# A change to a kernel

A Trainium2 kernel in raw Bass. Each change is traced through the code before it is run; then its result is given, and at the end why.

## The inputs

From the reference program:

~~~python
D_MODEL = 1024
BATCH = 1
SEQ = 1024
DEPTH = 1
DEC_BATCH = 8
DEC_SEQ = 16
PAST_LEN = 256
CHUNK = 64
HEAD_DIM = 64
D_MIX = D_MODEL
D_FOX = D_MIX // 4
H_FOX = D_FOX // HEAD_DIM
D_BAND = D_MIX // 4
H_BAND = D_BAND // HEAD_DIM
D_LRU = D_MIX // 2
LRU_BLOCKS = 8
LRU_BW = D_LRU // LRU_BLOCKS
LRU_CONV = 4
RGLRU_C = 8.0
BAND_PREV = 8
BAND_LEN = (BAND_PREV + 1) * CHUNK
BAND_KEEP = BAND_PREV * CHUNK
REL_CLIP = 128
N_REL = REL_CLIP + CHUNK
D_FF = 3 * D_MODEL
FFN_CONV = 3
FOX_QBLOCK = 128
RMS_EPS = 1e-6
NEG_INF = -1e30
ATTN_SCALE = HEAD_DIM ** -0.5
SPLIT_SIZES = (D_FOX, D_FOX, D_FOX, H_FOX, D_LRU, D_LRU, D_BAND, D_BAND, D_BAND)
N_IN = 3 * D_FOX + H_FOX + 2 * D_LRU + 3 * D_BAND
kernel_name = 'hybrid_streaming_encoder_step'
~~~

The reference program's inputs, by name, type and shape:

~~~text
x_prompt: float32 [1, 1024, 1024]
x_sample: float32 [8, 16, 1024]
cache_fox_k: float32 [1, 8, 256, 4, 64]
cache_fox_v: float32 [1, 8, 256, 4, 64]
cache_fox_logf: float32 [1, 8, 256, 4]
cache_band_k: float32 [1, 8, 256, 4, 64]
cache_band_v: float32 [1, 8, 256, 4, 64]
state_lru_h: float32 [1, 8, 512]
state_lru_conv: float32 [1, 8, 3, 512]
state_ffn_conv: float32 [1, 8, 2, 3072]
norm_g: float32 [1, 4, 1024]
w_in: float32 [1, 1024, 2564]
b_forget: float32 [1, 4]
lru_conv_w: float32 [1, 4, 512]
lru_conv_b: float32 [1, 512]
lru_wa: float32 [1, 8, 64, 64]
lru_ba: float32 [1, 512]
lru_wx: float32 [1, 8, 64, 64]
lru_bx: float32 [1, 512]
lru_lambda: float32 [1, 512]
rel_bias: float32 [1, 4, 192]
w_out: float32 [1, 1024, 1024]
w_up: float32 [1, 1024, 6144]
ffn_conv_w: float32 [1, 3, 3072]
ffn_conv_b: float32 [1, 3072]
w_down: float32 [1, 3072, 1024]
~~~

## The kernel

This version passes the check below. Parts that the changes do not touch are left out, as marked.

~~~python
# ... lines 1 to 3 stand in the diff
F32 = mybir.dt.float32
F32R = mybir.dt.float32r
BF16 = mybir.dt.bfloat16
ALU = mybir.AluOpType
ACT = mybir.ActivationFunctionType
AX = mybir.AxisListType
P = 128
D = 1024
KD = D // P
SEQ = 1024
NPT = SEQ // P
NS, TS = 8, 16
T = SEQ + NS * TS
NT = T // P
CW = T // 3
PAST = 256
CHUNK, HD = 64, 64
H = 4
DH = H * HD
DL = 512
LT = DL // P
# ... lines 25 to 36 left out
LH = LCONV - 1
LPAD = LH + SEQ + NS * (LH + TS)
LW = LPAD - LH
FH = FCONV - 1
FPAD = FH + SEQ + NS * (FH + TS)
FW = FPAD - FH
C_FQ, C_FK, C_FV, C_FA = 0, DH, 2 * DH, 3 * DH
C_X = 3 * DH + H
C_Y = C_X + DL
C_BQ = C_Y + DL
C_BK, C_BV = C_BQ + DH, C_BQ + 2 * DH
UNITS = [("x", C_X), ("x", C_X + 256), ("y", C_Y), ("y", C_Y + 256), ("fk", C_FK), ("fv", C_FV),
# ... lines 49 to 72 stand in the diff
    def prompt(kind, order):
        return [unit((kind, 2 * hp, q), (kind, 2 * hp + 1, q)) for q in order for hp in range(H // 2)]
    def pairs_of(kind):
        return [unit((kind, 2 * u), (kind, 2 * u + 1)) for u in range(2)]
    def with_turns(turns, units):
        mixed = [x for p, turn in enumerate(turns) for x in (turn, units[p])]
# ... lines 79 to 85 left out
STEPS = attention_steps()
NSTEP = len(STEPS)
NUNIT = NSTEP // 2
REAL = [n for n, st in enumerate(STEPS) if st[0][0] != "k"]
COUNT = {n: r for r, n in enumerate(REAL)}
NREAL = len(REAL)
NOUT = NREAL // 2
KEY_TURNS = [n for n, st in enumerate(STEPS) if st[0] == "kt"]
# ... lines 94 to 101 left out
def key_blocks(step):
    if step[0] == "pf":
        return 0, step[2] + 1
    first = max(0, step[2] - 4)
# ... lines 106 to 113 stand in the diff
                lot = [(kind + "_p", t0, np_, 0)]
            else:
                lot = [(kind + "_scr", t0, 3, 0)]
                if tg == 1:
                    lot.append((kind + "_p", 4, 2, 1))
                if tg == 2:
                    lot.append((kind + "_p", 6, 2, 0))
            if tg == 2:
                lot.append((kind + "_s", 8, 1, 2))
            lots.append(lot)
    return lots
STORES = stage_stores()
def stores_until(slot, s):
    return sum(len(STORES[q]) for q in range(s + 1) if q % 2 == slot)
def bank_of(q):
    return (6 + q) % 8
class Chain:
    def __init__(self, eng, sem):
        self.eng, self.sem, self.base, self.n = eng, sem, 0, 0
    def __call__(self, ins):
        self.n += 1
        ins.then_inc(self.sem, 1)
        self.eng.wait_ge(self.sem, self.base + self.n)
def encoder_step(nc, i, o):
    with ExitStack() as ctx:
        def sb(name, shape, dt=F32, stack=ctx):
            return stack.enter_context(nc.sbuf_tensor(name, shape, dt))
        def sem(name):
            return ctx.enter_context(nc.semaphore(name))
# ... lines 143 to 147 left out
        lru_state = sb("lru_state", [P, LT, 36])
        stat = sb("stat", [P, 320])
        logf = sb("logf", [P, NT, H])
        with ExitStack() as s:
            act_hi = sb("act_hi", [P, KD, T], F32R, s)
            act_lo = sb("act_lo", [P, KD, T], F32R, s)
        with ExitStack() as s:
            kt_f = sb("kt_f", [P, 2, T], F32, s)
            kt_b = sb("kt_b", [P, 2, T], F32, s)
            v_f = sb("v_f", [P, NT, DH], F32, s)
            v_b = sb("v_b", [P, NT, DH], F32, s)
            cache_v = sb("cache_v", [P, NS, 2, DH], F32, s)
# ... lines 160 to 163 left out
        with ExitStack() as s:
            x1_back = sb("x1_back", [P, NT, D], F32, s)
            ffn_rows = sb("ffn_rows", [18, DFF], F32, s)
# ... lines 167 to 172 stand in the diff
            cache_k_low = sb("cache_k_low", [P, NS // 2, 2, DH], F32, s)
# ... lines 174 to 181 stand in the diff
            square0 = sb("square0", [P, D], F32, s)
            chan_rows = sb("chan_rows", [P, 6, P], F32, s)
        with ExitStack() as s:
            f_acc = sb("f_acc", [P, NT, D], F32, s)
            f_hi = sb("f_hi", [P, FG, T], F32R, s)
            f_lo = sb("f_lo", [P, FG, T], F32R, s)
# ... lines 188 to 190 left out
        mix = sb("mix", [P, KD, T])
        with ExitStack() as s:
            gate_w = sb("gate_w", [P, 2, LT, P], F32, s)
            xpad = sb("xpad", [P, LPAD], F32, s)
            xconv = sb("xconv", [P, LW], F32, s)
# ... lines 196 to 204 stand in the diff
            k_rows = sb("k_rows", [P, NT, DH], F32, s)
            fox_mask_s = sb("fox_mask_s", [P, SK], F32, s)
            band_bias_s = sb("band_bias_s", [P, SK], F32, s)
            upper = sb("upper", [P, SK], F32, s)
            cache_logf = sb("cache_logf", [P, 2 * NS, H], F32, s)
        with ExitStack() as s:
            wx_hi = sb("wx_hi", [P, 2048], F32R, s)
            wx_lo = sb("wx_lo", [P, 2048], F32R, s)
# ... lines 213 to 219 stand in the diff
        state_rows = probs_t[:, 1, 512:1024]
        PS = ctx.enter_context(nc.psum_tensor("PS", [P, 8, 512], F32))
        x1_dram = nc.dram_tensor("x1_scratch", [T, D], F32, kind="Internal").ap()
        cum_dram = nc.dram_tensor("cum_scratch", [H, SEQ], F32, kind="Internal").ap()
        rel_dram = nc.dram_tensor("rel_scratch", [P, H * 384], F32, kind="Internal")
        kv_dram = {k + "_scr": nc.dram_tensor(k + "_scratch", [T, DH], F32, kind="Internal").ap() for k in ("bk", "bv")}
        kv_out = {}
        for kind, name in (("fk", "fox_k"), ("fv", "fox_v"), ("bk", "band_k"), ("bv", "band_v")):
# ... lines 228 to 233 left out
        w_in = i["w_in"][0]
# ... lines 235 to 241 left out
        def lru_const(k, j):
            return chan[:, 0, k * LT + j:k * LT + j + 1]
        lam = chan[:, 0, 7 * LT:8 * LT]
        h0 = chan[:, 0, 32:64].rearrange("p (b j) -> p b j", j=LT)
        lru_hist = chan[:, 2, 0:96].rearrange("p (b k j) -> p b k j", k=LH, j=LT)
# ... lines 247 to 269 left out
        rms_ready = sem("rms_ready")
        hi_ready = sem("hi_ready")
        lo_ready = sem("lo_ready")
# ... lines 273 to 280 stand in the diff
        conv_ready = sem("conv_ready")
        decay_ready = sem("decay_ready")
        root_ready = sem("root_ready")
        lru_done = sem("lru_done")
        lam_exp = sem("lam_exp")
# ... lines 286 to 295 stand in the diff
        logf_ready = sem("logf_ready")
        logf_turned = sem("logf_turned")
        cum_ready = sem("cum_ready")
# ... lines 299 to 351 left out
        R_OUT = 2 * NU
# ... lines 353 to 358 left out
        def ring(r, tiles, spare):
            assert COUNT[FIRST["pb"]] % 4 == 0
            s = r % 4
            if r < COUNT[FIRST["pb"]]:
                return (tiles[:, 0, :], tiles[:, 1, :], raw[:, spare, :], gains[:, spare, :])[s]
# ... lines 364 to 368 left out
        def probs_t_of(r):
            return ring(r, probs_t, 1)
        def turned_x(t):
            b0 = 6 - 2 * (t % 2)
            return PS[:, b0:b0 + 2, :].rearrange("p b (k c) -> p (b k) c", c=P)
        block = ctx.enter_context(nc.Block())
        @block.sync
        def _(sp):
            for t in range(3):
                sp.dma_start(x_in[:, t, :], rows_of(xp, xs, t)).then_inc(x_loaded[t], 16)
                if t == 0:
                    sp.dma_start(gains[:, 0, :], i["norm_g"][0, 0:1, :].to_broadcast([P, D]))\
                      .then_inc(gain_loaded, 16)
            def load_half(r, dst, src):
                if r >= 2:
                    sp.wait_ge(w_lo_ready, r - 1)
                sp.dma_start(dst, src).then_inc(raw_loaded[r % 2], 16)
# ... lines 386 to 393 stand in the diff
                sp.wait_ge(y_ready, t - 2)
# ... lines 395 to 403 stand in the diff
                if q == 0:
                    sp.wait_ge(probs_turned, COUNT[LAST["sf"]] + 1)
                    sp.wait_ge(att_out, outputs_until(LAST["sf"]))
                load_half(r, raw[:, r % 2, :].rearrange("p (k c) -> p k c", k=2),
                          w_out[k0 * P:(k0 + 2) * P, h * 512:(h + 1) * 512].rearrange("(k p) c -> p k c", p=P))
            sp.wait_ge(probs_turned, NREAL)
            sp.wait_ge(att_out, NOUT)
            for g in range(2):
                sp.dma_start(gains[:, g, :], i["norm_g"][0, 1 + g:2 + g, :].to_broadcast([P, D]))\
                  .then_inc(gain2_loaded, 16)
            def load_group_half(g, r0, k):
                sp.wait_ge(w_lo_ready, r0 + k - 1)
                if k < 2 * FG:
                    sp.dma_start(raw[:, k % 2, :].rearrange("p (k c) -> p k c", k=KD),
                                 w_up[:, bass.ds(g * (FG * P) + (k % 2 * DFF + k // 2 * P), P)]
                                 .rearrange("(k p) c -> p k c", p=P)).then_inc(raw_loaded[k % 2], 16)
                else:
                    sp.dma_start(raw[:, k % 2, :], w_down[bass.ds(g * (FG * P) + (k - 2 * FG) * P, P), :])\
# ... lines 422 to 424 left out
            for t in range(NT):
                if t == 0:
                    sp.wait_ge(att_out_used, NOUT)
                else:
                    sp.wait_ge(x1_ready, t)
                sp.dma_start(x_res[:, :], rows_of(xp, xs, t)).then_inc(res_loaded, 16)
            for k in range(2, 6):
                load_group_half(0, R_FFN, k)
            with sp.Fori(1, NG) as g:
                for k in range(6):
                    load_group_half(g, g * 6 + R_FFN, k)
            sp.wait_ge(y2_ready, NT)
            sp.dma_start(gains[:, 0, :], i["norm_g"][0, 3:4, :].to_broadcast([P, D])).then_inc(gain3_loaded, 16)
            sp.wait_ge(x1_stored, 16 * NT)
            sp.wait_ge(val_done, FT)
            sp.dma_start(x1_back[:, :, :], x1_dram.rearrange("(c p) d -> p c d", p=P)).then_inc(x1_loaded, 16)
            for t in range(NT):
                sp.wait_ge(y_final, t + 1)
                sp.dma_start(rows_of(yp, ys, t), f_acc[:, t, :]).then_inc(y_stored, 16)
            sp.wait_ge(y_stored, 16 * NT)
        @block.gpsimd
        def _(pool):
# ... lines 447 to 476 left out
            for s, lot in enumerate(STORES):
                pool.wait_ge(out_used, KV_OUTS[s] + 1)
                for name, t0, n, c in lot:
                    dst = kv_dram.get(name)
                    if dst is None:
                        dst = kv_out[name]
                    row0 = t0 - (4 if name in ("bk_p", "bv_p") else 0)
                    row0 = 0 if name.endswith("_s") else row0
                    pool.dma_start(tile_rows(dst, row0, n), stage[:, s % 2, c:c + n, :])\
                        .then_inc(stage_stored[s % 2], 16)
            last = len(STORES) - 1
            for q in range(2):
                pool.wait_ge(stage_stored[q], 16 * stores_until(q, last))
            pool.wait_ge(lru_done, LT)
# ... lines 491 to 509 left out
            pool.dma_start(o["fox_logf_s"].rearrange("l b s h -> (l b s) h"), logf[:, NPT, :]).then_inc(stored, 16)
# ... lines 511 to 513 left out
            pool.wait_ge(out_done, last_output(NU - 2) + 1)
            pool.dma_start(cum_b[:, :, :], cum_dram.rearrange("(a h) c -> a h c", a=1).to_broadcast([P, H, SEQ]))\
                .then_inc(cum_loaded, 16)
            pool.wait_ge(out_done, NO)
# ... lines 518 to 542 left out
            def load_cache_k(name):
                src = i[name][0].rearrange("b (k p) h d -> p b k (h d)", p=P)
                for half, dst in enumerate((cache_k_low, cache_k_high)):
                    pool.dma_start(dst[:, :, :, :], src[:, 4 * half:4 * half + 4]).then_inc(cache_k_loaded, 16)
            def load_cache_v(name):
                src = i[name][0].rearrange("b (k p) h d -> p b k (h d)", p=P)
                for half in range(2):
                    pool.dma_start(cache_v[:, 4 * half:4 * half + 4, :, :], src[:, 4 * half:4 * half + 4])\
# ... lines 551 to 566 left out
            for t in range(NT):
                pool.wait_ge(f_normed, t + 1)
                pool.tensor_tensor(f_acc[:, t, :], f_acc[:, t, :], x1_back[:, t, :], ALU.add).then_inc(y_final, 1)
# ... lines 570 to 574 left out
        def _(act):
            step = Chain(act, act_step)
            def norm_hi(t):
                act.wait_ge(x_turned, t + 1)
# ... lines 579 to 587 stand in the diff
                act.wait_ge(x_loaded[t % 3], 16 * (t // 3 + 1))
                step(act.activation(square0[:, :], x_in[:, t % 3, :], ACT.Square,
                                    accum_out=stat[:, SS0 + t:SS0 + t + 1]))
                act.activation(stat[:, RM0 + t:RM0 + t + 1], stat[:, SS0 + t:SS0 + t + 1], ACT.Sqrt,
# ... lines 592 to 594 left out
                if t in FIRST_SPLITS:
                    split_unit_half(0, FIRST_SPLITS.index(t))
            norm_hi(NT - 1)
            def split_unit(u):
                if u >= 3:
                    act.wait_ge(out_done, last_output(u - 3) + 1)
                for half in range(2):
# ... lines 602 to 610 stand in the diff
                    act.wait_ge(out_done, n + 1)
                    act.activation(mix[:, MIX_OF_X[j], :].rearrange("p (b c) -> p b c", b=3), banks[:, :, 0:CW],
                                   ACT.Copy).then_inc(out_used, 1)
                    if j == 0:
                        act.wait_ge(chan_turned, 1)
                        act.activation(chan[:, 0:4, :].rearrange("p s c -> p (s c)"), PS[:, 6, :], ACT.Copy)\
                           .then_inc(chan_ready, 1)
                        act.activation(chan[:, 4:6, :].rearrange("p s c -> p (s c)"), PS[:, 7, 0:256], ACT.Copy)\
                           .then_inc(chan_ready, 1)
                        act.wait_ge(lam_exp, 1)
                        act.activation(stat[:, TMP + LT:TMP + 2 * LT], stat[:, TMP:TMP + LT], ACT.Exp, scale=-1.0)\
                           .then_inc(lam_exp_ready, 1)
                elif kind == "y":
                    act.wait_ge(out_done, n + 1)
                    act.activation(mix[:, 2 + j, :].rearrange("p (b c) -> p b c", b=3), banks[:, :, 0:CW],
                                   ACT.Gelu_apprx_tanh).then_inc(out_used, 1)
                elif kind in ("gate_r", "gate_i"):
                    if kind == "gate_r" and j >= 1:
                        act.wait_ge(lru_done, j)
                    act.wait_ge(out_done, n + 1)
                    if kind == "gate_r" and j == 0:
                        act.wait_ge(chan_ready, 2)
                    g = 0 if kind == "gate_r" else 1
                    act.activation((gate_r, gate_i)[g][:, :].rearrange("p (b c) -> p b c", b=3),
                                   banks[:, :, 0:LW // 3], ACT.Sigmoid, bias=lru_const(5 + g, j)).then_inc(out_used, 1)
                    if g:
                        act.wait_ge(out_used, n + 1)
                        if j == 0:
                            act.wait_ge(lam_ready, 2)
                        step(act.activation(xpad[:, 0:LW], gate_r[:, :], ACT.Tanh, scale=stat[:, SP4 + j:SP4 + j + 1]))
                        act.activation(gate_r[:, :], gate_r[:, :], ACT.Exp, scale=stat[:, SP8 + j:SP8 + j + 1])\
# ... lines 642 to 652 stand in the diff
                    act.activation(mix[:, (0 if kind == "fq" else 6) + j, :].rearrange("p (b c) -> p b c", b=3),
                                   banks[:, :, 0:CW], ACT.Copy, scale=QS).then_inc(out_used, 1)
                    if kind == "fq" and j == 0:
                        act.wait_ge(state_turned, 1)
                        act.activation(state_rows[0:36, :], PS[0:36, 7, :], ACT.Copy).then_inc(rows_ready, 1)
# ... lines 658 to 670 stand in the diff
            def turned_back(r):
                n = REAL[r]
                act.wait_ge(probs_turned, r + 1)
                if r >= 4:
# ... lines 675 to 677 left out
                if r == 2:
                    act.wait_ge(w_lo_ready, 2 * NU)
                w = 3 * P if STEPS[n][0][0] == "s" else widths(n)
                act.activation(probs_t_of(r)[:, 0:w], PS[:, 4:6, :].rearrange("p b c -> p (b c)")[:, 0:w], ACT.Copy)\
# ... lines 682 to 688 left out
            def out_split(q):
                if q == 0:
                    act.wait_ge(att_out, outputs_until(LAST["sb"]))
                split_hi(R_OUT + q, w_hi[:, q // 2, (q % 2) * 1024:(q % 2 + 1) * 1024])
            assert not is_real(0) and not is_real(1)
            for m in range(NUNIT):
# ... lines 695 to 702 left out
                if m in OUT_SPLITS:
                    out_split(OUT_SPLITS.index(m))
            act.wait_ge(att_out_used, NOUT)
            def mix_hi(t):
                act.activation(act_hi[:, :, t * P:(t + 1) * P], mix[:, :, t * P:(t + 1) * P], ACT.Copy)\
                   .then_inc(hi_ready, 1)
            mix_hi(0)
            for q in (6, 7):
                split_hi(R_OUT + q, wx_hi[:, (q - 6) * 1024:(q - 5) * 1024])
            for t in range(1, MIX_AHEAD):
                mix_hi(t)
            def split_group_half(q, k):
                act.wait_ge(raw_loaded[k % 2], q)
                act.activation(w_hi[:, k // 2, (k % 2) * 1024:(k % 2 + 1) * 1024], raw[:, k % 2, :], ACT.Copy)\
                   .then_inc(w_hi_ready, 1)
            def landed(g, k):
                return (g * 3 + (R_FFN // 2 + k // 2 + 1)) * 16
            def h2_half(t):
                act.wait_ge(y2_turned, t + 1)
                act.activation(act_hi[:, :, t * P:(t + 1) * P],
                               PS[:, 4:6, :].rearrange("p b (k c) -> p (b k) c", c=P), ACT.Copy).then_inc(h2_hi, 1)
# ... lines 724 to 749 left out
            def ffn_tile(j, c):
# ... lines 751 to 753 left out
                act.activation(gate_pad[:, FH:FH + 2 * CW].rearrange("p (b c) -> p b c", b=2), PS[:, 0:2, 0:CW],
                               ACT.Copy)
                act.activation(gate_pad[:, FH + 2 * CW:FH + SEQ], PS[:, 2, 0:SEQ - 2 * CW], ACT.Copy)
                act.activation(gate_pad[:, FH + SEQ:].rearrange("p (b c) -> p b c", b=NS)[:, :, FH:],
                               PS[:, 2, SEQ - 2 * CW:CW].rearrange("p (b c) -> p b c", b=NS), ACT.Copy)\
# ... lines 759 to 761 left out
            def ffn_hi(j, c):
                act.wait_ge(f_ready, j + 1)
                act.activation(f_hi[:, c, :], gate_pad[:, FH:FH + T], ACT.Copy).then_inc(f_hi_ready, 1)
            def ffn_group(g, more):
                for c in range(FG):
                    ffn_tile(g * FG + c, c)
                    ffn_hi(g * FG + c, c)
                    if more:
                        act.wait_ge(val_done, g * FG + (c + 1))
                        for half in range(2):
                            split_group_half(landed(g + 1, 2 * c + half), 2 * c + half)
# ... lines 773 to 779 left out
            def state_rows_out(c):
                act.wait_ge(ffn_turned, c + 1)
                act.activation(ffn_rows[:, c * 512:(c + 1) * 512], PS[0:18, bank_of(8 + c), :], ACT.Copy)\
# ... lines 783 to 793 left out
        def _(dve):
            step = Chain(dve, dve_step)
            def subtract(out, a, hi):
                return dve.tensor_tensor(out, a, hi.bitcast(F32), ALU.subtract)
            def softplus_of_minus(out, z, e, n, tmp):
                q, q2, s = (stat[:, tmp + k * n:tmp + (k + 1) * n] for k in range(3))
                step(dve.tensor_scalar(q, e, 2.0, None, ALU.add))
# ... lines 801 to 804 left out
                for k in (15, 13, 11, 9, 7, 5, 3):
                    step(dve.scalar_tensor_tensor(s, s, 1.0 / k, q2, ALU.add, ALU.mult))
                step(dve.scalar_tensor_tensor(s, s, 1.0, q, ALU.add, ALU.mult))
                step(dve.tensor_scalar(q, z, -1.0, 0.0, ALU.mult, ALU.max))
                return dve.scalar_tensor_tensor(out, s, 2.0, q, ALU.mult, ALU.add)
            def norm_lo(t):
                dve.wait_ge(hi_ready, t + 1)
                cols = slice(t * P, (t + 1) * P)
# ... lines 813 to 822 stand in the diff
                dve.wait_ge(rms_ready, t + 1)
                step(dve.reciprocal(stat[:, RR0 + t:RR0 + t + 1], stat[:, RM0 + t:RM0 + t + 1]))
                if t >= 2:
# ... lines 826 to 830 left out
                if t in FIRST_SPLITS:
                    split_unit_half(0, FIRST_SPLITS.index(t))
            norm_lo(NT - 1)
            def split_unit(u):
                for half in range(2):
                    split_unit_half(u, half)
            pitch = LH + TS
            def lru_conv(j):
                x = mix[:, MIX_OF_X[j], :]
                dve.wait_ge(out_used, OUTS.index(("x", j // 2, j)) + 1)
# ... lines 841 to 843 left out
                news = x[:, SEQ:T].rearrange("p (b c) -> p b c", b=NS)
# ... lines 845 to 848 left out
                step(dve.tensor_scalar(xconv[:, :], xpad[:, 0:LW], lru_const(0, j), lru_const(4, j), ALU.mult, ALU.add))
                for k in range(1, LCONV):
                    ins = dve.scalar_tensor_tensor(xconv[:, :], xpad[:, k:k + LW], lru_const(k, j), xconv[:, :],
                                                   ALU.mult, ALU.add)
                    if k < LCONV - 1:
                        step(ins)
                ins.then_inc(conv_ready, 1)
            def lru_scan(j):
                dve.wait_ge(decay_ready, j + 1)
                step(dve.tensor_tensor(gate_i[:, :], gate_i[:, :], xconv[:, :], ALU.mult))
                step(dve.scalar_tensor_tensor(gate_i[:, :], gate_r[:, :], 1.0, gate_i[:, :], ALU.add, ALU.mult))
                dve.wait_ge(root_ready, j + 1)
                step(dve.tensor_tensor(gate_i[:, :], gate_i[:, :], xpad[:, 0:LW], ALU.mult))
                starts = slice(SEQ + LH - 1, SEQ + LH - 1 + pitch * (NS - 1) + 1, pitch)
                dve.memset(gate_r[:, starts], 0.0)
                step(dve.tensor_copy(gate_i[:, starts], h0[:, :, j]))
                step(dve.tensor_tensor_scan(xconv[:, :], gate_r[:, :], gate_i[:, :], 0.0, ALU.mult, ALU.add))
                first = SEQ + LH
                y = mix[:, 2 + j, :]
                dve.wait_ge(out_used, OUTS.index(("y", 2 + j // 2, j)) + 1)
                dve.tensor_tensor(y[:, 0:SEQ], y[:, 0:SEQ], xconv[:, 0:SEQ], ALU.mult)
                ys_ = y[:, SEQ:T].rearrange("p (b c) -> p b c", b=NS)
                last = first + (NS - 1) * pitch
                dve.tensor_tensor(ys_[:, 0:NS - 1, :], ys_[:, 0:NS - 1, :],
                                  xconv[:, first:last].rearrange("p (b c) -> p b c", c=pitch)[:, :, 0:TS], ALU.mult)
                dve.tensor_tensor(ys_[:, NS - 1, :], ys_[:, NS - 1, :], xconv[:, last:last + TS], ALU.mult)
                dve.tensor_copy(lru_state[:, j, 0:1], xconv[:, SEQ - 1:SEQ])
# ... lines 876 to 883 stand in the diff
            step(softplus_of_minus(stat[:, SP4:SP4 + LT], lam, stat[:, TMP + LT:TMP + 2 * LT], LT, TMP + 2 * LT))
            dve.tensor_scalar(stat[:, SP8:SP8 + LT], stat[:, SP4:SP4 + LT], -8.0, None, ALU.mult).then_inc(lam_ready, 1)
            dve.wait_ge(lam_ready, 1)
            dve.tensor_scalar(stat[:, SP4:SP4 + LT], stat[:, SP4:SP4 + LT], 4.0, None, ALU.mult).then_inc(lam_ready, 1)
            lru_conv(0)
            split_unit(3)
            split_unit(4)
            for j in range(LT):
                lru_scan(j)
                if j < LT - 1:
                    split_unit(5 + j)
                    lru_conv(j + 1)
            for u in range(8, NU):
# ... lines 897 to 906 stand in the diff
            dve.tensor_scalar(logf[:, :, :].rearrange("p t h -> p (t h)"), az, -1.0, None, ALU.mult)\
               .then_inc(logf_ready, 1)
            step(dve.memset(one_rows, 1.0))
            dve.wait_ge(logf_turned, 1)
            dve.tensor_tensor_scan(cum_rows, one_rows, PS[0:H, 6:8, :].rearrange("p b c -> p (b c)"), 0.0,
                                   ALU.mult, ALU.add).then_inc(cum_ready, 1)
            def spread_queries(tile0):
                dve.wait_ge(q_blocks_zero, 1)
                for h in range(H):
                    t, rows = h // 2, slice(64 * (h % 2), 64 * (h % 2) + 64)
                    last = dve.tensor_copy(q_blocks[rows, :, t, TS * h:TS * (h + 1)],
                                           mix[rows, tile0 + t, SEQ:T].rearrange("p (b c) -> p b c", b=NS))
                last.then_inc(q_blocks_ready, 1)
            def new_frames_mask():
# ... lines 921 to 926 left out
                step(dve.tensor_reduce(fox_mask_s[:, PAST:SK], future.rearrange("p g c -> p c g"), AX.X, ALU.add))
            def forget_rows():
                blk = stat[:, BLK:BLK + NS]
                new = logf[:, NPT, :].rearrange("p (h a) -> p h a", a=1).to_broadcast([P, H, TS])
# ... lines 931 to 952 left out
            def take_scores(n):
# ... lines 954 to 960 left out
                if st[0][0] == "k":
                    kt = kt_f if st[0] == "kf" else kt_b
                    cols, w = (slice(0, SEQ), SEQ) if st[1] < 2 else (slice(SEQ, T), P)
                    dve.tensor_copy(kt[:, st[1] % 2, cols], src[:, 0:w]).then_inc(scores_used, 1)
# ... lines 965 to 983 left out
            def normalise(r):
# ... lines 985 to 990 left out
                if st[0][0] == "s":
                    for b2 in range(2):
                        rows, c0 = slice(64 * b2, 64 * b2 + 64), 512 + TS * (2 * st[1] + b2)
# ... lines 994 to 999 left out
            def take_output(v):
                st, bank = STEPS[REAL[2 * v]], 6 + v % 2
                dve.wait_ge(att_out, v + 1)
                if st[0][0] == "s":
                    tile0 = 0 if st[0] == "sf" else 6
                    c0 = SEQ + 2 * TS * st[1]
# ... lines 1006 to 1018 left out
            for m in range(NUNIT):
# ... lines 1020 to 1037 left out
                if m in OUT_SPLITS:
                    q = OUT_SPLITS.index(m)
                    cols = slice((q % 2) * 1024, (q % 2 + 1) * 1024)
                    split_lo(R_OUT + q, w_hi[:, q // 2, cols], w_lo[:, q // 2, cols])
            take_output(NOUT - 1)
            def mix_lo(t):
                cols = slice(t * P, (t + 1) * P)
                dve.wait_ge(hi_ready, NT + t + 1)
                subtract(act_lo[:, :, cols], mix[:, :, cols], act_hi[:, :, cols]).then_inc(lo_ready, 1)
            mix_lo(0)
            for q in (6, 7):
                half = slice((q - 6) * 1024, (q - 5) * 1024)
# ... lines 1050 to 1053 left out
            def split_group_half(r, k):
                cols = slice((k % 2) * 1024, (k % 2 + 1) * 1024)
                dve.wait_ge(w_hi_ready, r + 1)
                subtract(w_lo[:, k // 2, cols], raw[:, k % 2, :], w_hi[:, k // 2, cols]).then_inc(w_lo_ready, 1)
            def h2_lo_half(t):
                cols = slice(t * P, (t + 1) * P)
# ... lines 1060 to 1062 left out
            for t in range(NT):
# ... lines 1064 to 1075 left out
                dve.tensor_tensor(x1[:, :], x1[:, :], x_res[:, :], ALU.add).then_inc(x1_ready, 1)
# ... lines 1077 to 1091 left out
            def ffn_tile(j, c):
# ... lines 1093 to 1103 left out
                dve.scalar_tensor_tensor(gate_conv[:, :], gate_pad[:, 2:2 + FW], ffn_const[:, bass.ds(j + 2 * FT, 1)],
                                         gate_conv[:, :], ALU.mult, ALU.add).then_inc(fconv_ready, 1)
# ... lines 1106 to 1111 left out
                first = SEQ + FH
# ... lines 1113 to 1116 left out
                dve.tensor_tensor(gate_pad[:, FH + T - TS:FH + T], PS[:, 5, CW - TS:CW],
                                  gate_conv[:, FW - TS:FW], ALU.mult).then_inc(f_ready, 1)
                dve.wait_ge(f_hi_ready, j + 1)
                subtract(f_lo[:, c, :], gate_pad[:, FH:FH + T], f_hi[:, c, :]).then_inc(f_lo_ready, 1)
            def add_output(g, q):
                dve.wait_ge(down_done, g * 18 + (q + 1))
                acc = f_acc[:, q // 2, (q % 2) * 512:(q % 2 + 1) * 512]
                dve.tensor_tensor(acc, acc, PS[:, bank_of(q), :], ALU.add).then_inc(added, 1)
            def ffn_tiles(g, more):
                for c in range(FG):
                    ffn_tile(g * FG + c, c)
                    if more:
                        for half in range(2):
                            split_group_half(g * 6 + (R_FFN + 6 + 2 * c + half), 2 * c + half)
# ... lines 1131 to 1156 left out
        def _(pe):
            bank_cols = lambda b, w: PS[:, b, 0:w]
            def turn(out, in_, rows=P):
                return pe.transpose(out, in_, ident[0:rows, 0:rows])
            acts = (act_hi, act_lo)
            def channels_out(banks, w, width=P, chunks=range(3)):
                for n, (wp, ap) in enumerate(((0, 0), (0, 1), (1, 0))):
                    for k in range(KD):
                        for c in chunks:
                            last = pe.matmul(PS[0:width, banks + c, 0:CW], w(wp, k),
                                             acts[ap][:, k, c * CW:(c + 1) * CW],
                                             start=(n == 0 and k == 0), stop=(n == 2 and k == KD - 1))
                return last
            pe.wait_ge(consts_ready, 2)
            def turn_x(t):
                pe.wait_ge(y_ready, t + 1)
                if t >= 2:
                    pe.wait_ge(lo_ready, t - 1)
                for k in range(KD):
                    last = turn(turned_x(t)[:, k, :], y_in[:, t % 2, k * P:(k + 1) * P])
                last.then_inc(x_turned, 1)
# ... lines 1178 to 1184 stand in the diff
            for t in range(4):
                turn_x(t)
            first_output(0, 0, False)
# ... lines 1188 to 1198 left out
            pe.wait_ge(chan_loaded, 16 * 12)
            for s in range(6):
                last = turn(PS[:, 6 + s // 4, (s % 4) * P:(s % 4 + 1) * P], chan_rows[:, s, :])
# ... lines 1202 to 1208 stand in the diff
                b0 = 3 * (n % 2)
                if n >= 2:
                    pe.wait_ge(out_used, n - 1)
# ... lines 1212 to 1218 stand in the diff
                    for m, (ap, wp) in enumerate(((0, 0), (0, 1), (1, 0))):
# ... lines 1220 to 1243 stand in the diff
                if (kind, j) == ("fq", 1):
                    pe.wait_ge(rows_ready, 1)
                    pe.wait_ge(logf_ready, 1)
                    for t in range(NPT):
                        last = turn(PS[0:H, 6 + t // 4, (t % 4) * P:(t % 4 + 1) * P], logf[:, t, :])
                    last.then_inc(logf_turned, 1)
            def turn_keys(n):
# ... lines 1251 to 1259 left out
                if st[0] == "kt":
                    cached = cache_k_low if st[1] < 2 else cache_k_high
                    for b2 in range(2):
                        for t in range(2):
                            for k in range(2):
                                c0 = (2 * t + k) * P
                                last = turn(PS[:, 2 * s + b2, c0:c0 + P],
                                            cached[:, 2 * (st[1] % 2) + b2, k, t * P:(t + 1) * P])
                else:
                    t = st[1] % 2
                    for b, c in enumerate(range(NPT) if st[1] < 2 else [NPT]):
                        last = turn(PS[:, 2 * s + b // 4, (b % 4) * P:(b % 4 + 1) * P],
                                    k_rows[:, c, t * P:(t + 1) * P])
                last.then_inc(scores_ready, 1)
            def prompt_scores(m):
# ... lines 1275 to 1277 left out
                k0, nk = key_blocks(STEPS[2 * m])
# ... lines 1279 to 1285 left out
                for b, n_b in chunks:
                    masked = fox and b == len(chunks) - 1
                    c0 = (k0 + 4 * b) * P
                    for s in range(2):
                        rows = slice(64 * s, 64 * s + 64)
                        last = pe.matmul(PS[:, 2 * s + b, 0:n_b * P], mix[rows, tile, q * P:(q + 1) * P],
                                         kt[rows, t, c0:c0 + n_b * P], start=not masked, stop=True,
# ... lines 1293 to 1295 left out
            def sample_scores(n):
# ... lines 1297 to 1318 left out
                for t in range(2):
                    for b2 in range(2):
                        b = 2 * p + b2
                        c0 = SEQ + TS * b
# ... lines 1323 to 1355 left out
            def values(v):
# ... lines 1357 to 1370 left out
                if st[0][0] == "p":
                    vals = v_f if st[0] == "pf" else v_b
                    k0, nk = key_blocks(st)
# ... lines 1374 to 1379 left out
                else:
                    new = v_f if st[0] == "sf" else v_b
                    for s in range(2):
                        turned = probs_t_of(2 * v + s)
                        for t in range(2):
                            for b2 in range(2):
                                b = 2 * (st[1] + s) + b2
                                c0 = 256 * s + (2 * t + b2) * 64
# ... lines 1388 to 1393 left out
            pe.wait_ge(out_used, NO)
# ... lines 1395 to 1419 left out
            pe.wait_ge(w_lo_ready, R_OUT + 4)
            for t in range(NT):
# ... lines 1422 to 1424 left out
                for h in range(2):
                    if t == 0 and h == 1:
                        pe.wait_ge(w_lo_ready, R_OUT + 8)
# ... lines 1428 to 1441 left out
            pe.wait_ge(w_lo_ready, R_FFN + 1)
# ... lines 1443 to 1445 left out
            pe.wait_ge(w_lo_ready, R_FFN + 2)
# ... lines 1447 to 1450 left out
            def down(g, q, ks):
                t, cols = q // 2, slice((q % 2) * 512, (q % 2 + 1) * 512)
# ... lines 1453 to 1464 left out
            def ffn_group(g, tiles, is_last):
                for c in tiles:
                    j = g * FG + c
                    for half in range(2):
                        pe.wait_ge(w_lo_ready, g * 6 + (R_FFN + 2 * c + half + 1))
                        if c == 0:
                            pe.wait_ge(added, g * 18 + (13, 16)[half])
                        else:
                            pe.wait_ge((gate_evac, f_ready)[half], j)
                        up_product(c, half, range(3)).then_inc((gate_done, val_done)[half], 1)
                pe.wait_ge(w_lo_ready, g * 6 + (R_FFN + 6))
# ... lines 1476 to 1513 left out
def kernel(**inputs):
# ... lines 1515 to 1518 left out
    arrays, ins, outs = {}, {}, {}
    for name in _NAMES:
        a = np.ascontiguousarray(inputs[name])
        arrays[f"in_{name}"] = a
        ins[name] = nc.dram_tensor(f"in_{name}", a.shape, mybir.dt.from_np(a.dtype), kind="ExternalInput").ap()
    for name, shape in _OUTPUTS:
        outs[name] = nc.dram_tensor(f"out_{name}", shape, F32, kind="ExternalOutput").ap()
# ... lines 1526 to 1528 left out
~~~

## The check

Each version is built for the chip and then run in the instruction-level simulator with its race detector on. The run must end, and the outputs must be finite and agree with the reference within bounds. A version can fail by a data race, a semaphore race, a deadlock, NaN or inf, wrong values, a read of memory that it has not written, or a refusal by the build. The simulator fills memory that was never written with NaN and refuses most reads of bytes that still belong to an earlier tile. The race detector takes semaphore waits and drains, with what follows from them, as order. Queue order serves between TensorE's matmuls and transposes, except in the row-tile case below; on another engine it does not order a compute instruction's write after an earlier compute instruction's read, whatever the distance. It also counts as data races, when nothing orders them, two engines on one PSUM bank and 32-partition quadrant, reads included; two matmuls from different row tiles of one tiling mode into one bank and quadrant; and two Pool instructions in which different Q7 cores both read or both write the same 16 partitions, the cores being counted from each operand's start partition. A wait on an engine's compute instruction covers its earlier compute instructions. Most reads of SBUF or PSUM bytes last written under another tensor's name are refused, padding included.

## Change 1, to the kernel above

~~~diff
--- before.py
+++ after.py
@@ -1,3 +1,4 @@
+import itertools
 from contextlib import ExitStack
 import concourse.bass as bass
 from concourse import mybir
@@ -49,24 +50,31 @@
          ("bk", C_BK), ("bv", C_BV), ("fq", C_FQ), ("bq", C_BQ)]
 KV = ("fk", "fv", "bk", "bv")
 NU = len(UNITS)
+FV = 5
+FVW = DH + H
+def unit_half(w, u, half):
+    n = KD // 2 * (FVW if u == FV else DH)
+    return w[:, 2048 * (u % 3) + half * n:2048 * (u % 3) + (half + 1) * n]
+def unit_of(w, u):
+    width = FVW if u == FV else DH
+    return w[:, 2048 * (u % 3):2048 * (u % 3) + KD * width].rearrange("p (k c) -> p k c", k=KD)
 MIX_OF_X = [0, 1, 6, 7]
 def projection_outputs():
     outs = []
     for u, (kind, _) in enumerate(UNITS):
         first = {"x": 2 * u, "y": 2 * (u - 2)}.get(kind, 0)
-        outs += [(kind, u, first + c) for c in range(3 if kind in KV else 2)]
+        if kind != "bk":
+            outs += [(kind, u, first + c) for c in range(3 if kind in KV else 2)]
     for j, after in enumerate(GATES_AFTER):
         at = outs.index(after) + 1
         outs[at:at] = [("gate_r", None, j), ("gate_i", None, j)]
-    at = outs.index(("bv", 7, 2)) + 1
-    outs[at:at] = [("fa", None, 0)]
     return outs
 GATES_AFTER = [("y", 2, 0), ("y", 3, 3), ("fk", 4, 2), ("fv", 5, 2)]
 OUTS = projection_outputs()
 NO = len(OUTS)
-KV_OUTS = [n for n, out in enumerate(OUTS) if out[0] in KV]
+KV_OUTS = [n for n, out in enumerate(OUTS) if out[0] in KV for _ in range(2 if out[0] == "bv" else 1)]
 def last_output(u):
-    return max(n for n, o in enumerate(OUTS) if o[1] == u)
+    return max(n for n, o in enumerate(OUTS) if o[1] == (7 if u == 6 else u))
 def attention_steps():
     def unit(a, b):
         return [a, b]
@@ -106,8 +114,8 @@
     return first, step[2] - first + 1
 def stage_stores():
     lots = []
-    for kind in KV:
-        for tg in range(3):
+    for kinds in (("fk",), ("fv",), ("bk", "bv")):
+        for tg, kind in itertools.product(range(3), kinds):
             t0 = 3 * tg
             np_ = 3 if tg < 2 else 2
             if kind[0] == "f":
@@ -167,6 +175,10 @@
             square3 = sb("square3", [P, D], F32, s)
         sb("region_a", [P, 2 * KD * T])
         with ExitStack() as s:
+            w_hi_all = sb("w_hi_all", [P, 3 * 2048 + 32], F32R, s)
+            sb("w_gap", [P, 96], F32, s)
+            w_lo_all = sb("w_lo_all", [P, 3 * 2048 + 32], F32R, s)
+        with ExitStack() as s:
             w_hi = sb("w_hi", [P, 3, 2048], F32R, s)
             w_lo = sb("w_lo", [P, 3, 2048], F32R, s)
         with ExitStack() as s:
@@ -174,8 +186,11 @@
             cum_b = sb("cum_b", [P, H, SEQ], F32, s)
             kt_s = sb("kt_s", [P, NS, 2, PAST], F32, s)
             cache_k_high = sb("cache_k_high", [P, NS // 2, 2, DH], F32, s)
-        sb("region_w", [P, 2 * 3 * 2048])
-        raw = sb("raw", [P, 2, 1024])
+        sb("region_w", [P, 2 * 3 * 2048 + 224])
+        raw_all = sb("raw", [P, 2 * 1040])
+        raw = raw_all[:, 16:16 + 2048].rearrange("p (s c) -> p s c", s=2)
+        def raw_half(r):
+            return raw_all[:, 1040 * (r % 2):1040 * (r % 2 + 1)] if r // 2 == FV else raw[:, r % 2, :]
         with ExitStack() as s:
             x_in = sb("x_in", [P, 3, D], F32, s)
             y_in = sb("y_in", [P, 2, D], F32, s)
@@ -196,9 +211,6 @@
             gate_r = sb("gate_r", [P, LW], F32, s)
             gate_i = sb("gate_i", [P, LW], F32, s)
             stage = sb("stage", [P, 2, 3, DH], F32, s)
-            fa_raw = sb("fa_raw", [P, KD, H], F32, s)
-            fa_hi = sb("fa_hi", [P, KD, H], F32R, s)
-            fa_lo = sb("fa_lo", [P, KD, H], F32R, s)
         with ExitStack() as s:
             probs = sb("probs", [P, 2, 1024], F32, s)
             probs_t = sb("probs_t", [P, 2, 1024], F32, s)
@@ -213,7 +225,6 @@
             x_res = sb("x_res", [P, D], F32, s)
             x1 = sb("x1", [P, D], F32, s)
             y2 = sb("y2", [P, D], F32, s)
-        fa_rows = probs_t[0:H, :, :].rearrange("p a b -> p (a b)")[:, 0:T]
         cum_rows = probs[0:H, 0, 0:SEQ]
         one_rows = probs[0:H, 1, 0:SEQ]
         rel_rows = k_rows[:, 0:6, :].rearrange("p a b -> p (a b)").rearrange("p (h c) -> p h c", h=H)
@@ -273,8 +284,6 @@
         raw_loaded = [sem("raw_loaded0"), sem("raw_loaded1")]
         w_hi_ready = sem("w_hi_ready")
         w_lo_ready = sem("w_lo_ready")
-        fa_loaded = sem("fa_loaded")
-        fa_split = sem("fa_split")
         gate_w_loaded = sem("gate_w_loaded")
         out_done = sem("out_done")
         out_used = sem("out_used")
@@ -286,10 +295,8 @@
         lam_ready = sem("lam_ready")
         stage_stored = [sem("stage_stored0"), sem("stage_stored1")]
         att_tables = sem("att_tables")
-        fa_turned = sem("fa_turned")
         fa_arg_ready = sem("fa_arg_ready")
         fa_exp_ready = sem("fa_exp_ready")
-        fa_ready = sem("fa_ready")
         eps_ready = sem("eps_ready")
         lam_exp_ready = sem("lam_exp_ready")
         y_stored = sem("y_stored")
@@ -386,8 +393,9 @@
             def load_in(r):
                 c0 = UNITS[r // 2][1]
                 k0 = 4 * (r % 2)
-                load_half(r, raw[:, r % 2, :].rearrange("p (k c) -> p k c", k=4),
-                          w_in[k0 * P:(k0 + 4) * P, c0:c0 + 256].rearrange("(k p) c -> p k c", p=P))
+                width = FVW if r // 2 == FV else DH
+                load_half(r, raw_half(r).rearrange("p (k c) -> p k c", k=4),
+                          w_in[k0 * P:(k0 + 4) * P, c0:c0 + width].rearrange("(k p) c -> p k c", p=P))
             load_in(0)
             load_in(1)
             for t in range(3, NT):
@@ -395,9 +403,6 @@
                 sp.dma_start(x_in[:, t % 3, :], rows_of(xp, xs, t)).then_inc(x_loaded[t % 3], 16)
             for r in range(2, 2 * NU):
                 load_in(r)
-                if r == 4:
-                    sp.dma_start(fa_raw[:, :, :], w_in[:, C_FA:C_FA + H].rearrange("(k p) c -> p k c", p=P))\
-                      .then_inc(fa_loaded, 16)
             for q in range(8):
                 r = R_OUT + q
                 h, k0 = q // 4, 2 * (q % 4)
@@ -579,9 +584,9 @@
                 act.activation(act_hi[:, :, t * P:(t + 1) * P], turned_x(t), ACT.Copy).then_inc(hi_ready, 1)
             def split_hi(r, dst):
                 act.wait_ge(raw_loaded[r % 2], 16 * (r // 2 + 1))
-                act.activation(dst, raw[:, r % 2, :], ACT.Copy).then_inc(w_hi_ready, 1)
+                act.activation(dst, raw_half(r), ACT.Copy).then_inc(w_hi_ready, 1)
             def split_unit_half(u, half):
-                split_hi(2 * u + half, w_hi[:, u % 3, half * 1024:(half + 1) * 1024])
+                split_hi(2 * u + half, unit_half(w_hi_all, u, half))
             act.wait_ge(eps_ready, 1)
             act.activation(stat[:, TMP:TMP + 1], stat[:, EPSC:EPSC + 1], ACT.Sqrt)
             for t in range(NT):
@@ -602,9 +607,7 @@
                     split_unit_half(u, half)
             for u in range(1, 3):
                 split_unit(u)
-            act.wait_ge(fa_loaded, 16)
-            act.activation(fa_hi[:, :, :], fa_raw[:, :, :], ACT.Copy).then_inc(fa_split, 1)
-            staged = 0
+            staged, pending = 0, []
             for n, (kind, u, j) in enumerate(OUTS):
                 banks = PS[:, 3 * (n % 2):3 * (n % 2) + 3, :]
                 if kind == "x":
@@ -642,11 +645,15 @@
                            .then_inc(decay_ready, 1)
                         act.activation(xpad[:, 0:LW], xpad[:, 0:LW], ACT.Sqrt).then_inc(root_ready, 1)
                 elif kind in KV:
-                    if staged >= 2:
-                        act.wait_ge(stage_stored[staged % 2], 16 * stores_until(staged % 2, staged - 2))
                     act.wait_ge(out_done, n + 1)
-                    act.activation(stage[:, staged % 2, :, :], banks[:, :, 0:DH], ACT.Copy).then_inc(out_used, 1)
-                    staged += 1
+                    for part in range(2 if kind == "bv" else 1):
+                        if staged >= 2:
+                            act.wait_ge(stage_stored[staged % 2], 16 * stores_until(staged % 2, staged - 2))
+                        ins = act.activation(stage[:, staged % 2, :, :], banks[:, :, DH * part:DH * (part + 1)], ACT.Copy)
+                        staged += 1
+                    if kind == "fv":
+                        ins = act.activation(logf[:, 3 * j:3 * j + 3, :], banks[:, :, DH:FVW], ACT.Copy)
+                    ins.then_inc(out_used, 1)
                 elif kind in ("fq", "bq"):
                     act.wait_ge(conv_ready, LT)
                     act.wait_ge(out_done, n + 1)
@@ -658,13 +665,13 @@
                         act.wait_ge(fa_arg_ready, 1)
                         act.activation(stat[:, TMP + 72:TMP + 108], stat[:, TMP + 36:TMP + 72], ACT.Exp, scale=-1.0)\
                            .then_inc(fa_exp_ready, 1)
-                elif kind == "fa":
-                    act.wait_ge(lru_done, LT)
-                    act.wait_ge(out_done, n + 1)
-                    act.activation(fa_rows.rearrange("p (b c) -> p b c", b=3), banks[0:H, :, 0:CW], ACT.Copy)\
-                       .then_inc(out_used, 1)
-                if u is not None and n == last_output(u) and u + 3 < NU:
-                    split_unit(u + 3)
+                for v in ((6, 7) if u == 7 else (u,)):
+                    if v is not None and n == last_output(v) and v + 3 < NU:
+                        pending.append(v + 3)
+                if n + 1 == NO or OUTS[n + 1][0] not in ("gate_r", "gate_i"):
+                    for v in pending:
+                        split_unit(v)
+                    pending = []
             def widths(n):
                 st = STEPS[n]
                 return SK if st[0][0] == "s" else P * key_blocks(st)[1]
@@ -813,10 +820,9 @@
                 subtract(act_lo[:, :, cols], turned_x(t), act_hi[:, :, cols]).then_inc(lo_ready, 1)
             def split_lo(r, hi, lo):
                 dve.wait_ge(w_hi_ready, r + 1)
-                subtract(lo, raw[:, r % 2, :], hi).then_inc(w_lo_ready, 1)
+                subtract(lo, raw_half(r), hi).then_inc(w_lo_ready, 1)
             def split_unit_half(u, half):
-                cols = slice(half * 1024, (half + 1) * 1024)
-                split_lo(2 * u + half, w_hi[:, u % 3, cols], w_lo[:, u % 3, cols])
+                split_lo(2 * u + half, unit_half(w_hi_all, u, half), unit_half(w_lo_all, u, half))
             dve.memset(stat[:, EPSC:EPSC + 1], EPS).then_inc(eps_ready, 1)
             dve.wait_ge(gain_loaded, 16)
             for t in range(NT):
@@ -876,8 +882,6 @@
                 dve.tensor_copy(lru_state[:, j, 1:9], xconv[:, first + TS - 1:last + TS:pitch]).then_inc(lru_done, 1)
             for u in range(1, 3):
                 split_unit(u)
-            dve.wait_ge(fa_split, 1)
-            subtract(fa_lo[:, :, :], fa_raw[:, :, :], fa_hi[:, :, :]).then_inc(fa_ready, 1)
             dve.wait_ge(chan_ready, 2)
             dve.scalar_tensor_tensor(stat[:, TMP:TMP + LT], lam, -1.0, lam, ALU.mult, ALU.max).then_inc(lam_exp, 1)
             dve.wait_ge(lam_exp_ready, 1)
@@ -897,10 +901,10 @@
                 split_unit(u)
             z, az, e = (stat[:, TMP + 36 * k:TMP + 36 * (k + 1)] for k in range(3))
             dve.wait_ge(bf_loaded, 16)
-            dve.wait_ge(fa_turned, 1)
+            dve.wait_ge(out_used, OUTS.index(("fv", FV, 2)) + 1)
             bf = stat[:, BF_:BF_ + H].rearrange("p (a h) -> p a h", a=1).to_broadcast([P, NT, H])
             step(dve.tensor_tensor(z.rearrange("p (t h) -> p t h", h=H),
-                                   PS[:, 6, 0:NT * H].rearrange("p (t h) -> p t h", h=H), bf, ALU.add))
+                                   logf[:, :, :], bf, ALU.add))
             dve.scalar_tensor_tensor(az, z, -1.0, z, ALU.mult, ALU.max).then_inc(fa_arg_ready, 1)
             dve.wait_ge(fa_exp_ready, 1)
             step(softplus_of_minus(az, z, e, 36, TMP + 36 * 3))
@@ -1178,7 +1182,7 @@
             def first_output(j, c, last):
                 pe.wait_ge(w_lo_ready, 2)
                 pe.wait_ge(lo_ready, 3 * (c + 1))
-                w0 = [w[:, 0, :].rearrange("p (k c) -> p k c", k=KD) for w in (w_hi, w_lo)]
+                w0 = [unit_of(w, 0) for w in (w_hi_all, w_lo_all)]
                 ins = channels_out(3 * j, lambda part, k: w0[part][:, k, j * P:(j + 1) * P], chunks=[c])
                 if last:
                     ins.then_inc(out_done, 1)
@@ -1202,7 +1206,7 @@
             last.then_inc(chan_turned, 1)
             first_output(1, 2, True)
             seen = {0}
-            w_units = [w[:, 0, :].rearrange("p (k c) -> p k c", k=KD) for w in (w_hi, w_lo)]
+            w_units = [unit_of(w, 0) for w in (w_hi_all, w_lo_all)]
             for n, (kind, u, j) in enumerate(OUTS):
                 if n < 2:
                     continue
@@ -1212,7 +1216,9 @@
                 if u is not None and u not in seen:
                     seen.add(u)
                     pe.wait_ge(w_lo_ready, 2 * u + 2)
-                    w_units = [w[:, u % 3, :].rearrange("p (k c) -> p k c", k=KD) for w in (w_hi, w_lo)]
+                    w_units = [unit_of(w, u) for w in (w_hi_all, w_lo_all)]
+                    if kind == "bv":
+                        w_units = [w[:, 0:4096].rearrange("p (s k c) -> p k s c", s=2, k=KD) for w in (w_hi_all, w_lo_all)]
                 if kind in ("x", "y", "fq", "bq"):
                     last = channels_out(b0, lambda part, k: w_units[part][:, k, (j % 2) * P:(j % 2 + 1) * P])
                 elif kind in KV:
@@ -1220,24 +1226,19 @@
                         for k in range(KD):
                             for c in range(3):
                                 t = 3 * j + c
-                                last = pe.matmul(bank_cols(b0 + c, DH), acts[ap][:, k, t * P:(t + 1) * P],
-                                                 w_units[wp][:, k, :], start=(m == 0 and k == 0),
-                                                 stop=(m == 2 and k == KD - 1))
+                                width = {"fk": DH, "fv": FVW, "bv": 2 * DH}[kind]
+                                moving = w_units[wp][:, k, :, :] if kind == "bv" else w_units[wp][:, k, :]
+                                last = pe.matmul(bank_cols(b0 + c, width), acts[ap][:, k, t * P:(t + 1) * P],
+                                                 moving, start=(m == 0 and k == 0), stop=(m == 2 and k == KD - 1))
                 elif kind in ("gate_r", "gate_i"):
                     pe.wait_ge(conv_ready, j + 1)
                     pe.wait_ge(gate_w_loaded, 64)
                     for c in range(3):
                         last = pe.matmul(bank_cols(b0 + c, LW // 3), gate_w[:, int(kind == "gate_i"), j, :],
                                          xconv[:, c * (LW // 3):(c + 1) * (LW // 3)], start=True, stop=True)
-                else:
-                    pe.wait_ge(fa_ready, 1)
-                    last = channels_out(b0, lambda part, k: (fa_hi, fa_lo)[part][:, k, :], H)
                 last.then_inc(out_done, 1)
                 if (kind, j) == ("fq", 0):
-                    pe.wait_ge(out_used, OUTS.index(("fa", None, 0)) + 1)
-                    for t in range(NT):
-                        last = turn(PS[:, 6, t * H:(t + 1) * H], fa_rows[:, t * P:(t + 1) * P], H)
-                    last.then_inc(fa_turned, 1)
+                    pe.wait_ge(lru_done, LT)
                     for k in range(LT):
                         last = turn(PS[0:36, 7, k * P:(k + 1) * P], lru_state[:, k, :])
                     last.then_inc(state_turned, 1)
~~~

### Trace

1. Hunks in order.
   - `itertools` is imported. `FV`, `FVW`=260, `unit_half` and `unit_of` are added.
   - `projection_outputs` drops bk and fa. `KV_OUTS` repeats bv. `last_output(6)` maps to unit 7.
   - `stage_stores` interleaves bk and bv.
   - New names `w_hi_all`, `w_gap` and `w_lo_all` overlay `w_hi`/`w_lo`. `region_w` grows by 224 floats.
   - `raw` becomes a view of a 2080-float tensor.
   - `fa_raw`, `fa_hi`, `fa_lo`, `fa_rows` and four semaphores go.
   - SP: 260-wide loads for unit 5; the fa load goes.
   - ACT: new split targets, two staging copies for bv, a `logf` copy for fv, splits deferred past gates, the fa branch gone.
   - DVE: split targets; z reads `logf`.
   - PE: widths 260 and 512, the fa matmuls and turns gone, a wait on `lru_done`.

2. `OUTS` by hand: 0–3 x; 4 y0; 5,6 gates 0; 7 y1; 8,9 y2,y3; 10,11 gates 1; 12–14 fk; 15,16 gates 2; 17–19 fv; 20,21 gates 3; 22–24 bv; 25,26 fq; 27,28 bq. NO=29. `KV_OUTS` is 12,13,14,17,18,19,22,22,23,23,24,24, which is twelve entries for twelve lots.

3. Weight layout in floats: `w_hi_all` 0–6176, gap to 6272, `w_lo_all` 6272–12448, inside 12512. Unit 5 sits in slot 2: halves 4096–5136 and 5136–6176. Units 6 and 7 sit at 0–2048 and 2048–4096, so `"p (s k c) -> p k s c"` gives bk then bv. All reads of these units use the new names, which ACT and DVE wrote. The later `w_hi` reads follow `split_hi(R_OUT + q, w_hi[...])`, written under the old name.

4. Does the shifted lo half collide with an early load? In that overlay `cache_k_low` is 0–2048, `cum_b` 2048–6144, `kt_s` 6144–10240, `cache_k_high` 10240–12288. `cum_b` is loaded after `last_output(NU - 2) + 1` = 27, when fq is done. Unit 9's weights lie at 0–2048 and 6272–8320, outside it. PE passed `w_lo_ready` 18 for unit 8, so ACT's writes and DVE's reads of slots 1 and 2 are ordered as well. The call lines of the cache loads are left out; `pool.wait_ge(out_done, NO)` precedes them in the printed order.

5. `raw`: the view is 16–2064; r=10 takes 0–1040 and r=11 takes 1040–2080. Even halves end at 1040 and odd ones begin there, so no half crosses. r=10 waits `w_lo_ready` 9, which covers r=8; r=11 waits 10. The source is columns 512–772, and fa begins at 768, so the four extra columns are the right ones. 1040 = 4·260 fits the rearrange.

6. Slot reuse: `split_unit(8)` waits `out_done` 20 (fv2), unit 7 waits 15 (fk2), unit 9 waits `last_output(6)+1` = 25 (bv2), unit 6 waits 10. DVE's lo writes follow through `w_hi_ready`. The reuse of unit 6's slot before bv reads it is what the remapping prevents.

7. Deadlock through deferred splits? ACT does unit 3 at n=1, 4 at 3, 5 at 7, 6 at 11, 7 at 16, 8 at 21, 9 at 24. DVE runs scan 0, split 5, conv 1, scan 1, split 6, conv 2, scan 2, split 7, conv 3, scan 3, splits 8 and 9.
   - PE's gate 1 needs `conv_ready` 2, after split 5, whose hi comes at n=7.
   - Scan 1 needs `decay_ready` 2 at n=11, and split 6 needs the hi issued just after it; conv 2 then precedes gate 2 at n=15.
   - Gate 3 needs conv 3 after split 7, whose hi comes at n=16.
   - bv needs `w_lo_ready` 16, which is split 7, already before gate 3.
   
   Every wait points backwards, so the chain runs.

8. Staging at n=22: part 0 is staged=6 and waits for store 4; part 1 is staged=7 and waits for store 5. Those are fv lots released by `out_used` 19 and 20. At n=23, staged=8 waits for lot 6, which Pool starts at `out_used` 23, incremented after part 1 of n=22. No part waits for a lot of its own output. The increment sits on the last copy and covers the earlier one, so PE's reuse of the banks at n+2 is ordered. Lots 6,7 are bk,bv of tg 0, matching part 0 and part 1.

9. Matmul legality: bv output is 512 fp32, exactly one bank; the moving operand is [P,2,256] with step 2048 along the partition, partitions from dim 0. The Trainium skill's PSUM page allows up to 512 fp32 columns in one bank. Whether the builder compares the output and moving ranks is not printed; the element counts agree. fv writes 260 columns, and columns 256–260 go to `logf[:, 3j:3j+3, :]`, so nine tiles are filled.

10. DVE's z reads `logf` after `out_used` 20, which is fv2 and covers fv0 and fv1. The read is chained by `step`, so DVE's later write of `logf` follows it. Token-on-partition orientation matches the old turned layout.

11. Removed waits include ACT's `lru_done` wait before `fa_rows`, and DVE's `fa_turned`. Does `state_rows` overwrite live `gate_r`? PE now executes `pe.wait_ge(lru_done, LT)` before `state_turned`, and ACT waits for that. DVE's `one_rows` memset over `xpad` comes after `fa_exp_ready`, which ACT posts after `state_turned`, after all gates. From z up to its wait for `fa_exp_ready` DVE writes only `stat` temporaries.
    PE's bank 7 write follows ACT's chan copy, because PE passed `out_used` 24 and that copy precedes n=1's increment. Bank 6 now has no DVE reader there. ACT at n=25 waits `fa_arg_ready`; DVE reaches it after split 9, whose hi was made at n=24. That closes without a cycle.

12. ACT's fq writes to `mix` still wait `conv_ready` 4, so the x slots have been read. Pool still waits for all stores and `lru_done` before going on to its later loads.

13. Space: about 1 KiB per partition is added; the total cannot be formed.

14. Weighing: no race, cycle or stale name follows from the printed lines. The riskiest access is `state_rows` over `gate_r`, closed by `pe.wait_ge(lru_done, LT)`. The residual risk is the builder's acceptance of the [P,2,256] moving operand, and space. The forecast is a pass.

Verdict before the run: it passes the check (chance of passing: 84 in 100).

### Result

The version passed the check. It also gave the right result on a Trainium2 chip.

## Why change 1 passed

A near version read memory that it had not written, or went out of bounds:

~~~text
RuntimeError: Attempt to read data for sbuf tensor w_hi (id: 32) accessed memory that's potentially conflicting with
  - w_hi_all (line 148, 
~~~

From that version to this one:

~~~diff
--- before.py
+++ after.py
@@ -1183,5 +1183,5 @@
                 pe.wait_ge(w_lo_ready, 2)
                 pe.wait_ge(lo_ready, 3 * (c + 1))
-                w0 = [w[:, 0, :].rearrange("p (k c) -> p k c", k=KD) for w in (w_hi, w_lo)]
+                w0 = [unit_of(w, 0) for w in (w_hi_all, w_lo_all)]
                 ins = channels_out(3 * j, lambda part, k: w0[part][:, k, j * P:(j + 1) * P], chunks=[c])
                 if last:
@@ -1207,5 +1207,5 @@
             first_output(1, 2, True)
             seen = {0}
-            w_units = [w[:, 0, :].rearrange("p (k c) -> p k c", k=KD) for w in (w_hi, w_lo)]
+            w_units = [unit_of(w, 0) for w in (w_hi_all, w_lo_all)]
             for n, (kind, u, j) in enumerate(OUTS):
                 if n < 2:
~~~

The easiest place to break was the renaming of the weight buffers. The input projection's splits now write `unit_half(w_hi_all, u, half)` and `unit_half(w_lo_all, u, half)`, while `w_hi` and `w_lo` remain as other names over the same region. The check's rule decides: most reads of bytes last written under another tensor's name are refused.

PE's code names unit 0's weights in two places: `w0 = [unit_of(w, 0) for w in (w_hi_all, w_lo_all)]` in `first_output`, and the initial `w_units = [unit_of(w, 0) for w in (w_hi_all, w_lo_all)]`. Only the first feeds matmuls and must use the new names: the loop skips `n < 2`, and at n=2 unit 1 is new and replaces `w_units` before any use. The near version kept `(w_hi, w_lo)` in exactly these two lines, and its message names a read of `w_hi` conflicting with `w_hi_all`. The first such read is likely the one in `first_output(0, 0, False)`; the message does not name the instruction.

For `w_lo` the old name would also have given a wrong place: `w_lo_all` starts at float 6272 of the region, `w_lo` at 6144. For unit 0, `w_hi` and `w_hi_all` have the same addresses, so there only the name differs. Later `w_hi` reads follow `split_hi(R_OUT + q, w_hi[...])`, written under the old name.

The trace in hindsight. The forecast was right. Step 3 decided it: "All reads of these units use the new names" is the condition that the near version breaks, but for unit 0: the step speaks of units 5, 6 and 7 and does not quote the unit 0 read. Step 11's "Bank 6 now has no DVE reader there" holds for ("fq", 0) only: for ("fq", 1) PE still turns `logf` into banks 6 and 7 and DVE scans `PS[0:H, 6:8, :]`; what went is the read of `PS[:, 6, 0:NT * H]`. Recounted: 29 outputs, twelve `KV_OUTS`, 6176, 6272 and 12448 floats, and the split waits 10, 15, 20 and 25 agree with the code. Step 4 rested on left-out cache load calls and step 13 formed no total. The pass settles the doubts on the [P,2,256] moving operand and on space; the chip run gave the right result too.

To carry over. When a change gives an overlaid buffer a new name and layout, list every reader of the old name, including those set up before the main loop, and check that each reads under the name and offset last written.
